# MLA prompt scores: rotary query parts repacked by SBUF-to-SBUF DMA into a 64-row layout, and the chunk mask moved from a matmul to a vector write

A Trainium2 kernel in raw Bass, reviewed for correctness before it was run.

## The reference

~~~python
import jax, jax.numpy as jnp
from jax import lax
import numpy as np
D_MODEL = 1024
BATCH = 1
SEQ = 512
DEPTH = 2
DEC_BATCH = 1
DEC_SEQ = 32
PAST_LEN = 1024
CHUNK = 64
Q_BLOCK = 128
D_PLE = 256
SB_HEADS = 8
SB_HEAD_DIM = 64
MLA_HEADS = 8
MLA_NOPE = 64
MLA_ROPE = 32
MLA_V = 64
KV_LORA = 128
D_FF = 2816
CONV_W = 3
ROPE_THETA = 10000.0
EPS = 1e-6
SB_W = SB_HEADS * SB_HEAD_DIM
MLA_QW = MLA_HEADS * (MLA_NOPE + MLA_ROPE)
MLA_OW = MLA_HEADS * MLA_V
IN_COLS = 3 * SB_W + MLA_QW + KV_LORA + MLA_ROPE + 2 * D_MODEL
SPLIT_POINTS = (SB_W, 2 * SB_W, 3 * SB_W, 3 * SB_W + MLA_QW, 3 * SB_W + MLA_QW + KV_LORA,
                3 * SB_W + MLA_QW + KV_LORA + MLA_ROPE, 3 * SB_W + MLA_QW + KV_LORA + MLA_ROPE + D_MODEL)
SB_SCALE = SB_HEAD_DIM ** -0.5
MLA_SCALE = (MLA_NOPE + MLA_ROPE) ** -0.5
kernel_name = 'stickbreak_mla_convffn_stream_step'
def rmsnorm(x, g):
    xf = x.astype(jnp.float32)
    y = xf * lax.rsqrt(jnp.mean(xf * xf, axis=-1, keepdims=True) + EPS)
    return (y * g.astype(jnp.float32)).astype(x.dtype)
def rope(x, pos):
    half = x.shape[-1] // 2
    freqs = jnp.power(ROPE_THETA, -jnp.arange(half, dtype=jnp.float32) / half)
    ang = pos.astype(jnp.float32)[:, None] * freqs[None, :]
    shape = (1, pos.shape[0]) + (1,) * (x.ndim - 3) + (half,)
    cos, sin = jnp.cos(ang).reshape(shape), jnp.sin(ang).reshape(shape)
    xf = x.astype(jnp.float32)
    x1, x2 = xf[..., :half], xf[..., half:]
    return jnp.concatenate([x1 * cos - x2 * sin, x1 * sin + x2 * cos], axis=-1).astype(x.dtype)
def sb_attend(q, k, v, q_pos, k_pos):
    z = jnp.einsum('bqhd,bkhd->bhqk', q, k).astype(jnp.float32) * SB_SCALE
    visible = k_pos[None, :] < q_pos[:, None]
    log_1mb = jnp.where(visible, jax.nn.log_sigmoid(-z), 0.0)
    suffix = lax.cumsum(log_1mb, axis=3, reverse=True) - log_1mb
    a = jnp.where(visible, jnp.exp(jax.nn.log_sigmoid(z) + suffix), 0.0)
    return jnp.einsum('bhqk,bkhd->bqhd', a.astype(v.dtype), v)
def mla_attend(q_lat, q_rope, c_kv, k_rope, q_pos, k_pos):
    s = (jnp.einsum('bqhl,bkl->bhqk', q_lat, c_kv).astype(jnp.float32)
         + jnp.einsum('bqhr,bkr->bhqk', q_rope, k_rope).astype(jnp.float32)) * MLA_SCALE
    visible = (k_pos[None, :] // CHUNK) <= (q_pos[:, None] // CHUNK)
    p = jax.nn.softmax(jnp.where(visible, s, -jnp.inf), axis=-1)
    return jnp.einsum('bhqk,bkl->bqhl', p.astype(c_kv.dtype), c_kv)
def sweep_query_blocks(fn, qs, q_pos):
    B, S = qs[0].shape[:2]
    nb = S // Q_BLOCK
    def to_blocks(a):
        return jnp.moveaxis(a.reshape((B, nb, Q_BLOCK) + a.shape[2:]), 1, 0)
    out = lax.map(lambda args: fn(args[0], args[1]),
                  (tuple(to_blocks(a) for a in qs), q_pos.reshape(nb, Q_BLOCK)))
    out = jnp.moveaxis(out, 0, 1)
    return out.reshape((B, S) + out.shape[3:])
def trunk_layer(x, p, pos, past, lw):
    (w_in, ckv_gain, w_uk, w_uv, w_proj_sb, w_proj_mla, w_out, g_pre_mix, g_post_mix,
     g_pre_ffn, g_post_ffn, w_up, conv_w, conv_b, w_down, w_ple_gate, w_ple_proj) = lw
    B, T, _ = x.shape
    h = rmsnorm(x, g_pre_mix)
    q_sb, k_sb, v_sb, q_mla, ckv, k_rope, gate_a, gate_b = jnp.split(h @ w_in, SPLIT_POINTS, axis=-1)
    q_sb = q_sb.reshape(B, T, SB_HEADS, SB_HEAD_DIM)
    k_sb = k_sb.reshape(B, T, SB_HEADS, SB_HEAD_DIM)
    v_sb = v_sb.reshape(B, T, SB_HEADS, SB_HEAD_DIM)
    q_mla = q_mla.reshape(B, T, MLA_HEADS, MLA_NOPE + MLA_ROPE)
    q_nope, q_rope = q_mla[..., :MLA_NOPE], rope(q_mla[..., MLA_NOPE:], pos)
    ckv = rmsnorm(ckv, ckv_gain)
    k_rope = rope(k_rope, pos)
    q_lat = jnp.einsum('bthn,lhn->bthl', q_nope, w_uk)
    if past is None:
        k_pos = pos
        conv_past = jnp.zeros((B, CONV_W - 1, 2 * D_FF), x.dtype)
        o_sb = sweep_query_blocks(lambda qs, qp: sb_attend(qs[0], k_sb, v_sb, qp, k_pos), (q_sb,), pos)
        o_lat = sweep_query_blocks(lambda qs, qp: mla_attend(qs[0], qs[1], ckv, k_rope, qp, k_pos),
                                   (q_lat, q_rope), pos)
    else:
        pk, pv, pc, pr, conv_past = past
        k_all = jnp.concatenate([pk, k_sb], axis=1)
        v_all = jnp.concatenate([pv, v_sb], axis=1)
        c_all = jnp.concatenate([pc, ckv], axis=1)
        r_all = jnp.concatenate([pr, k_rope], axis=1)
        k_pos = jnp.arange(pk.shape[1] + T, dtype=jnp.int32)
        o_sb = sb_attend(q_sb, k_all, v_all, pos, k_pos)
        o_lat = mla_attend(q_lat, q_rope, c_all, r_all, pos, k_pos)
    o_mla = jnp.einsum('bthl,lhv->bthv', o_lat, w_uv)
    y_a = o_sb.reshape(B, T, SB_W) @ w_proj_sb
    y_b = o_mla.reshape(B, T, MLA_OW) @ w_proj_mla
    mix = (jax.nn.sigmoid(gate_a) * y_a + jax.nn.sigmoid(gate_b) * y_b) @ w_out
    x = x + rmsnorm(mix, g_post_mix)
    u = rmsnorm(x, g_pre_ffn) @ w_up
    u_ext = jnp.concatenate([conv_past, u], axis=1)
    uc = conv_b
    for i in range(CONV_W):
        uc = uc + u_ext[:, i:i + T] * conv_w[i]
    gate, val = uc[..., :D_FF], uc[..., D_FF:]
    f = (jax.nn.gelu(gate, approximate=True) * val) @ w_down
    x = x + rmsnorm(f, g_post_ffn)
    x = x + jax.nn.sigmoid(x @ w_ple_gate) * (p @ w_ple_proj)
    new_conv = u_ext[:, -(CONV_W - 1):]
    return x, (k_sb, v_sb, ckv, k_rope, new_conv)
def setup_inputs(seed: int = 0) -> dict:
    key = jax.random.key(seed)
    ks = jax.random.split(key, 32)
    def nrm(k, shape, scale=1.0):
        return jax.random.normal(k, shape, jnp.float32) * scale
    def gain(k, n):
        return 1.0 + 0.01 * jax.random.normal(k, (DEPTH, n), jnp.float32)
    return {
        'x_prompt': nrm(ks[0], (BATCH, SEQ, D_MODEL)),
        'x_sample': nrm(ks[1], (DEC_BATCH, DEC_SEQ, D_MODEL)),
        'p_prompt': nrm(ks[2], (DEPTH, BATCH, SEQ, D_PLE)),
        'p_sample': nrm(ks[3], (DEPTH, DEC_BATCH, DEC_SEQ, D_PLE)),
        'cache_sb_k': nrm(ks[4], (DEPTH, DEC_BATCH, PAST_LEN, SB_HEADS, SB_HEAD_DIM)),
        'cache_sb_v': nrm(ks[5], (DEPTH, DEC_BATCH, PAST_LEN, SB_HEADS, SB_HEAD_DIM)),
        'cache_mla_ckv': nrm(ks[6], (DEPTH, DEC_BATCH, PAST_LEN, KV_LORA)),
        'cache_mla_krope': nrm(ks[7], (DEPTH, DEC_BATCH, PAST_LEN, MLA_ROPE)),
        'state_ffn_conv': nrm(ks[8], (DEPTH, DEC_BATCH, CONV_W - 1, 2 * D_FF)),
        'w_in': nrm(ks[9], (DEPTH, D_MODEL, IN_COLS), D_MODEL ** -0.5),
        'ckv_gain': gain(ks[10], KV_LORA),
        'w_uk': nrm(ks[11], (DEPTH, KV_LORA, MLA_HEADS, MLA_NOPE), KV_LORA ** -0.5),
        'w_uv': nrm(ks[12], (DEPTH, KV_LORA, MLA_HEADS, MLA_V), KV_LORA ** -0.5),
        'w_proj_sb': nrm(ks[13], (DEPTH, SB_W, D_MODEL), SB_W ** -0.5),
        'w_proj_mla': nrm(ks[14], (DEPTH, MLA_OW, D_MODEL), MLA_OW ** -0.5),
        'w_out': nrm(ks[15], (DEPTH, D_MODEL, D_MODEL), D_MODEL ** -0.5),
        'g_pre_mix': gain(ks[16], D_MODEL),
        'g_post_mix': gain(ks[17], D_MODEL),
        'g_pre_ffn': gain(ks[18], D_MODEL),
        'g_post_ffn': gain(ks[19], D_MODEL),
        'w_up': nrm(ks[20], (DEPTH, D_MODEL, 2 * D_FF), D_MODEL ** -0.5),
        'conv_w': nrm(ks[21], (DEPTH, CONV_W, 2 * D_FF), CONV_W ** -0.5),
        'conv_b': nrm(ks[22], (DEPTH, 2 * D_FF), 0.01),
        'w_down': nrm(ks[23], (DEPTH, D_FF, D_MODEL), D_FF ** -0.5),
        'w_ple_gate': nrm(ks[24], (DEPTH, D_MODEL, D_MODEL), D_MODEL ** -0.5),
        'w_ple_proj': nrm(ks[25], (DEPTH, D_PLE, D_MODEL), D_PLE ** -0.5),
    }
def reference(x_prompt, x_sample, p_prompt, p_sample, cache_sb_k, cache_sb_v, cache_mla_ckv,
              cache_mla_krope, state_ffn_conv, w_in, ckv_gain, w_uk, w_uv, w_proj_sb, w_proj_mla,
              w_out, g_pre_mix, g_post_mix, g_pre_ffn, g_post_ffn, w_up, conv_w, conv_b, w_down,
              w_ple_gate, w_ple_proj):
    T_p = x_prompt.shape[1]
    T_s = x_sample.shape[1]
    past_len = cache_sb_k.shape[2]
    pos_p = jnp.arange(T_p, dtype=jnp.int32)
    pos_s = past_len + jnp.arange(T_s, dtype=jnp.int32)
    xp, xs = x_prompt, x_sample
    st_p, st_s = [], []
    for i in range(DEPTH):
        lw = (w_in[i], ckv_gain[i], w_uk[i], w_uv[i], w_proj_sb[i], w_proj_mla[i], w_out[i],
              g_pre_mix[i], g_post_mix[i], g_pre_ffn[i], g_post_ffn[i], w_up[i], conv_w[i],
              conv_b[i], w_down[i], w_ple_gate[i], w_ple_proj[i])
        xp, sp = trunk_layer(xp, p_prompt[i], pos_p, None, lw)
        past = (cache_sb_k[i], cache_sb_v[i], cache_mla_ckv[i], cache_mla_krope[i], state_ffn_conv[i])
        xs, ss = trunk_layer(xs, p_sample[i], pos_s, past, lw)
        st_p.append(sp)
        st_s.append(ss)
    sbk_p = jnp.stack([s[0] for s in st_p])
    sbv_p = jnp.stack([s[1] for s in st_p])
    ckv_p = jnp.stack([s[2] for s in st_p])
    kr_p = jnp.stack([s[3] for s in st_p])
    conv_p = jnp.stack([s[4] for s in st_p])
    sbk_s = jnp.stack([s[0] for s in st_s])
    sbv_s = jnp.stack([s[1] for s in st_s])
    ckv_s = jnp.stack([s[2] for s in st_s])
    kr_s = jnp.stack([s[3] for s in st_s])
    conv_s = jnp.stack([s[4] for s in st_s])
    return (xp, xs, sbk_p, sbv_p, ckv_p, kr_p, conv_p, sbk_s, sbv_s, ckv_s, kr_s, conv_s)
_drawn_inputs = setup_inputs
def setup_inputs(seed=0):
    import zlib
    import numpy as np
    out = dict(_drawn_inputs(seed))
    spreads = {}
    factors = {'ckv_gain': 5.378,
     'g_pre_mix': 4.326,
     'g_post_mix': 5.427,
     'g_pre_ffn': 4.95,
     'g_post_ffn': 7.569,
     'conv_b': 5.256,
     'cache_mla_ckv': 3.387,
     'cache_mla_krope': 3.044}
    for name, (base, spread) in spreads.items():
        noise = np.random.default_rng([zlib.crc32(name.encode()), seed]).standard_normal(out[name].shape)
        drawn = base * np.exp(spread * noise) if base else spread * noise
        out[name] = __import__('jax').numpy.asarray(drawn.astype(out[name].dtype))
    for name, factor in factors.items():
        out[name] = (out[name] * factor).astype(out[name].dtype)
    return out
~~~

## The kernel before

This version passed the check below.

Parts that the change does not touch are left out, as marked.

~~~python
from contextlib import ExitStack
import concourse.bass as bass
import numpy as np
from concourse import mybir
F32 = mybir.dt.float32
F32R = mybir.dt.float32r
BF16 = mybir.dt.bfloat16
ALU = mybir.AluOpType
ACT = mybir.ActivationFunctionType
P = 128
DEPTH = 2
D = 1024
KT = D // P
SEQ, DEC, PAST = 512, 32, 1024
T = SEQ + DEC
HT = T // 2
QB = SEQ // P
CB = PAST // P
TAIL = T - P
SH, SD = 8, 64
MH, NOPE, ROPE, MV, LORA = 8, 64, 32, 64, 128
CHUNK = 64
DFF = 2816
FT = DFF // P
PLE = 256
EPS = 1e-6
SB_SCALE = SD ** -0.5
MLA_SCALE = (NOPE + ROPE) ** -0.5
NEG = -1e30
PAIRS = SH // 2
CW = KT * P
FFN_PARTS = [8, 8, 6]
SLOTS = 4
RW = 24448
CHUNKS = [("v", i) for i in range(4)] + [("c", 0), ("kr", 0), ("ukuv", 0)]
# ... lines 36 to 42 left out
FFN = _up(0) + _up(1) + _down(0) + _up(2) + _down(1) + _down(2)
CHUNKS += FFN + [(n, j) for j in range(KT) for n in ("pleg", "plep")]
CHUNK_AT = {c: n for n, c in enumerate(CHUNKS)}
STREAM = [("c", 0), ("kr", 0), ("q", 0), ("k", 0), ("v", 0), ("v", 1), ("q", 1), ("k", 1), ("ukuv", 0), ("qr", 0),
# ... lines 47 to 50 left out
MIXES = [("yb", 0), ("yb", 1), ("ga", 4), ("gb", 4), ("ya", 2), ("yb", 2), ("ga", 5), ("gb", 5), ("ya", 3), ("yb", 3),
# ... lines 52 to 56 left out
ST_AT = {c: n for n, c in enumerate(STREAM)}
CACHES = [c for c in STREAM if c[0] in ("K", "V", "CC")]
NST = len(STREAM)
LOADS = [sum(KT // 2 if STREAM[m % NST][0] in ("v", "pp") else 1 for m in range(n % SLOTS, n + 1, SLOTS))
# ... lines 61 to 69 left out
V_GPM, V_GQM, V_GPF, V_GQF = 0, KT, 2 * KT, 3 * KT
V_CW = 4 * KT
V_CB = V_CW + 3 * 2 * FT
V_CG = V_CB + 2 * FT
V_ST = V_CG + 1
NV = V_ST + 2 * 2 * FT + 1
C_ONES, C_ID = 0, P
C_TRI, C_NEG1 = 2 * P, 3 * P
C_MD, C_MM, C_MT, C_MS = 4 * P, 5 * P, 6 * P, 7 * P
NCONST = 9 * P
def _q_swap(n=32):
    return [(i + n // 2) % n for i in range(n)]
def build(nc, x_in, p_in, wstream, vec, kc, vc, cct, cc, krc, consts, trig,
          y_out, k_out, v_out, c_out, kr_out, conv_out):
    top = ExitStack()
    with top:
        def sb(name, shape, dt=F32, stack=top):
            return stack.enter_context(nc.sbuf_tensor(name, shape, dt))
        ps = top.enter_context(nc.psum_tensor("ps", [P, 8, 512], F32))
# ... lines 89 to 99 left out
        with ExitStack() as shared:
            R = sb("R", [P, RW], F32R, shared)
        RF = sb("RF", [P, RW])
        with ExitStack() as shared:
            Ar = sb("Ar", [P, KT * T], F32R, shared)
        A = sb("A", [P, KT * T])
# ... lines 106 to 116 left out
        xf = xT[:, :].rearrange("p k t -> p (k t)")
        def carve(buf, off, *dims):
            n = int(np.prod(dims))
            assert off + n <= buf.shape[1], (off, n)
# ... lines 121 to 133 left out
        ATW = 10 * P
# ... lines 135 to 146 left out
        krT = reg(b4 + 2 * PAIRS * P, 2, T)
        cT = reg(b4 + 2 * PAIRS * P + 2 * T, 2, T)
        b5 = b4 + 2 * PAIRS * P + 4 * T
        qr_smp = reg(b5, 2, 2, P)
        ql_smp = reg(b5 + 4 * P, 2, MH, DEC)
        ctok = reg(b5 + 4 * P + 2 * MH * DEC, 2, P)
        ukuv = reg(b5 + 6 * P + 2 * MH * DEC, 2, CW)
        mixin = reg(b + 2 * PAIRS * T, 2, KT, T)
        g_s = [reg(0, 2, 8, T), reg(16 * T, 2, 8, T)]
        p_s = reg(32 * T, 2, 2, T)
        ple = carve(RF, 36 * T, KT, T)
        qn = carve(Ar, 0, 2, 2, T)
        qr = carve(Ar, 4 * T, 2, 2, T)
        ct_s = [carve(Ar, 0, 2, PAST // 2), reg(b2, 2, PAST // 2)]
        cr_s = [ukT, reg(b4, 2, PAST // 2)]
        SW = PAST + DEC
        bt = carve(xf, 0, 2, SW)
        om = carve(xf, 2 * SW, 2, SW + 1)
        o_tok = carve(acc, 0, 2, 2 * P)
        rsum, negmax, top3 = small[:, 0:4], small[:, 4:8], small[:, 8:11]
        cos, sin = mix[:, 0, 0:T], mix[:, 1, 0:T]
        sq = [mix[:, 2, 0:T], mix[:, 3, 0:T]]
        tmp = [mix[:, 4, 0:T], mix[:, 5, 0:T]]
        kraw, vraw = sq
        craw, rope = acc[:, :], tmp
# ... lines 172 to 183 left out
        ZB = 4
        def z_view(n, w):
            return ps[:, ZB + 2 * (n % 2):ZB + 2 * (n % 2) + 2, 0:w]
        def bt_view(n, w):
# ... lines 188 to 190 left out
        def om_view(n, w, by=0):
            return om[:, n % 2, 0:2 * 513].rearrange("p (r c) -> p r c", r=2)[:, :, 512 + by - w:512 + by]
        def wide(ap):
            return ap.rearrange("p (r c) -> p r c", r=2)
        def at_view(x, qb):
            o = qb * (qb + 1) // 2 * P
            return at[:, x, :, o:o + P * (qb + 1)]
        def backward(ap, n):
            return ap[:, n - 1::-1]
        late = RF[:, 0:4 * P]
        start_sq = [A[:, j * T:(j + 1) * T] for j in range(KT)]
        R_POS, R_NEG, R_MLA, R_MAX = range(4)
        units = [("s", t, qb) for t in (0, 1) for qb in range(QB)] + [("S", 0, 0)]
        units += [("s", t, qb) for t in (2, 3) for qb in range(QB)] + [("S", 1, 0)]
        NS = len(units)
        units += [("m", t, qb) for t in range(PAIRS) for qb in range(QB)] + [("M", 0, 0), ("M", 1, 0)]
        NU = len(units)
        STEPS = NU + 1
        def start(br, t):
            return units.index((br, t, 0))
        def spread(tiles, quotas):
            quarters, plan = [(t, i) for t in tiles for i in range(4)], []
            for n in quotas:
                plan.append(quarters[:n])
                quarters = quarters[n:]
            assert not quarters
            return plan
        FILL = spread([("v", 1), ("q", 1), ("k", 1), ("qr", 0), ("v", 2), ("q", 2), ("k", 2), ("qr", 1), ("v", 3), ("q", 3), ("k", 3),
# ... lines 219 to 222 left out
        AFTER = {0: [("vt", 0)], 1: [("ct", 0)], 2: [("vt", 1)], 6: [("vt", 2)], 11: [("vt", 3)], 13: [("ukt", 0)], 14: [("ot", 0)],
                 15: [("kv", 0)], 20: [("kv", 1)], 21: [("ot", 1)], 22: [("ql", 0)], 24: [("kv", 2)], 26: [("ql", 1)],
                 28: [("kv", 3)], 30: [("ql", 2)], 32: [("ql", 3)]}
        AHEAD = {start(br, t) + d: [("pv" + h + br, t)] for br in "sm" for t in range(PAIRS) for h, d in (("a", 3), ("b", 5))}
# ... lines 227 to 237 left out
        EVENTS = []
# ... lines 239 to 274 left out
        UPPER = {("nm", 1): (6, 7), ("nm", 2): (4, 5), ("nm", 3): (6, 7), ("nm", 0): (6, 7), ("upg", 1): (6, 7),
                 ("pleg", 2): (4, 5), ("pleg", KT - 1): (4, 5), ("q", 0): (4, 5), ("k", 0): (6, 7)}
        PT, BANKS, BEFORE, FRESH = [], {}, {}, {}
# ... lines 278 to 292 left out
        AT = {t: n for n, t in enumerate(PT)}
# ... lines 294 to 301 left out
        ACT_ONLY = {"qr", "rt", "ukt", "sv", "nm", "out", "plep"}
        DVE_ONLY = {"c", "kr", "v", "ga", "gb", "ya", "yb", "upg", "upv"}
# ... lines 304 to 327 left out
        EARLY = [t for s in range(NS) for t, i in fills(s) if i == 3 and t[0] in ("ga", "gb")]
        LATE = [t for s in range(NS, STEPS) for t, i in fills(s) if i == 3 and t[0] in ("ga", "gb")]
        GATES = EARLY + LATE + [t for t in MIXES if t[0] in ("ga", "gb")]
        ROPES = {("kr", 0): 0, ("qr", 0): 1, ("qr", 1): 2}
        names = ("w_hi w_lo p_done act_read dve_read vec_in trig_in act_step dve_step "
                 "sq_done acc_done rstd_done xn_used rt_set c_sq k_scaled xn_hi xn_lo r_mul x_add sq2_done sq2_sum zeroed "
                 "v_st k_raw k_st "
                 "z_done w_done b_done r_done a_done at_tr at_hi at_lo "
                 "ones_set cache_used "
                 "x_st x_back c_hi c_lo c_st rope_done rope_hi rope_lo kr_st "
                 "m_neg e_done p_scaled sig "
                 "mi_raw mi_hi mi_lo conv0 tail_done conv2 gelu_done g_raw g_hi g_lo "
                 "p_in p_hi p_lo conv_st").split()
        with ExitStack() as st:
            pre = {n: st.enter_context(nc.semaphore(n)) for n in
                   ("con_in", "late_in", *(f"x_in{k}" for k in range(KT)), "c_in", "half_hi", "half_lo", "y_done0", "y_gate0", "y_raw0", "made", "eps_made", "squares", "added", "summed", "logs", "roots",
                    "y_st")}
            SS = [{n: st.enter_context(nc.semaphore(f"{n}_{l}")) for n in names} for l in range(DEPTH)]
            raw_in = [st.enter_context(nc.semaphore(f"raw_in{i}")) for i in range(SLOTS)]
            block = st.enter_context(nc.Block())
            @block.sync
            def _(sp_):
                first = wstream[0, CHUNK_AT[STREAM[0]]]
                sp_.dma_start(raw[:, 0, 1, 0:CW // 2], first[:, 0:CW // 2]).then_inc(pre["c_in"], 16)
                for k in range(KT):
                    sp_.dma_start(xT[:, k], x_in[k * P:(k + 1) * P]).then_inc(pre[f"x_in{k}"], 16)
                    if k == 0:
                        sp_.dma_start(raw[:, 0, 1, CW // 2:CW], first[:, CW // 2:CW]).then_inc(raw_in[0], 16)
                sp_.dma_start(raw[:, 1, 1], wstream[0, CHUNK_AT[STREAM[1]]]).then_inc(raw_in[1], 16)
                sp_.dma_start(con[:], consts[:, 0:2 * P]).then_inc(pre["con_in"], 16)
                sp_.dma_start(raw[:, 2, 1], wstream[0, CHUNK_AT[STREAM[2]]]).then_inc(raw_in[2], 16)
                sp_.dma_start(late, consts[:, C_MD:C_MD + 4 * P]).then_inc(pre["late_in"], 16)
                sp_.dma_start(mix[:, 0:2, 0:T], trig.rearrange("p (a t) -> p a t", a=2)).then_inc(SS[0]["trig_in"], 16)
                x_dram = y_out.rearrange("(k p) t -> p k t", p=P)
                for layer in range(DEPTH):
                    S, old = SS[layer], SS[layer - 1]
                    state = [3 if layer == 0 else 0]
                    def source(c):
# ... lines 366 to 376 left out
                        return wstream[layer, CHUNK_AT[c], :, 0:chunk_floats(c)]
                    def load_to(n):
                        while state[0] < n:
                            i = state[0]
# ... lines 381 to 389 left out
                                                  wstream[layer, CHUNK_AT[("v", k)]].rearrange("p (k f) -> p k f", k=2)[:, :, f]
                                                  ).then_inc(arrived, 16)
                            elif c[0] == "pp":
                                for i4 in range(KT // 2):
                                    sp_.dma_start(dst[:, i4 * PLE:(i4 + 1) * PLE],
                                                  wstream[layer, CHUNK_AT[("plep", KT // 2 * c[1] + i4)], :, 0:PLE]
                                                  ).then_inc(arrived, 16)
                            else:
                                if c[0] in ("K", "V"):
                                    dst = dst.rearrange("p (b n) -> p b n", b=CB if c[0] == "K" else CB // 2)
                                sp_.dma_start(dst, source(c)).then_inc(arrived, 16)
                            state[0] += 1
                    load_to(ST_AT[("out", 3)])
                    sp_.wait_ge(S["mi_raw"], KT)
                    if layer > 0:
                        sp_.wait_ge(S["x_st"], 16)
                    sp_.dma_start(xT[:], x_dram if layer > 0 else x_in.rearrange("(k p) t -> p k t", p=P)).then_inc(S["x_back"], 16)
                    sp_.dma_start(mix[:, 0:2, 0:T], p_in[layer].rearrange("(k p) t -> p k t", p=P)).then_inc(S["p_in"], 16)
                    load_to(ST_AT[("down", len(FFN_PARTS) - 1, 2)])
                    sp_.wait_ge(S["tail_done"], 2 * FT)
                    sp_.dma_start(conv_out[layer], ctail[:]).then_inc(S["conv_st"], 16)
                    if layer < DEPTH - 1:
                        load_to(ST_AT[("pleg", 5)])
                        sp_.wait_ge(S["r_mul"], 2 * KT)
                        sp_.wait_ge(S["xn_lo"], 3 * KT)
# ... lines 415 to 418 left out
                    if layer == DEPTH - 1:
                        for j in range(KT - 1):
                            sp_.wait_ge(S["dve_read"], dread(("pleg", j)))
                            sp_.dma_start(x_dram[:, j], xT[:, j]).then_inc(pre["y_st"], 16)
                        sp_.wait_ge(pre["y_raw0"], 1)
                        sp_.dma_start(x_dram[:, KT - 1, 0:HT], xT[:, KT - 1, 0:HT]).then_inc(pre["y_st"], 16)
                        sp_.wait_ge(S["dve_read"], dread(("pleg", KT - 1)))
# ... lines 426 to 428 left out
            def _(pool):
                for layer in range(DEPTH):
                    S, old = SS[layer], SS[layer - 1]
                    PINNED = {("ukuv", 0): ukuv, ("CT", 0): ct_s[0], ("CT", 1): ct_s[1], ("CR", 0): cr_s[0], ("CR", 1): cr_s[1]}
                    for c, ch in enumerate(STREAM):
# ... lines 434 to 437 left out
                        if layer == 0 and ch in STREAM[0:2]:
                            if c == 0:
                                pool.wait_ge(pre["c_in"], 16)
                            else:
                                pool.wait_ge(raw_in[1], 16)
                                pool.wait_ge(S["xn_lo"], KT - 1)
                            w = CW // 2
                            nc.gpsimd.tensor_copy(dst[:, 0, 0:w], part[:, 0:w]).then_inc(pre["half_hi"], 1)
                            pool.wait_ge(pre["half_hi"], c + 1)
                            nc.gpsimd.tensor_tensor(dst[:, 1, 0:w], part[:, 0:w], dst[:, 0, 0:w].bitcast(F32),
                                                    ALU.subtract).then_inc(pre["half_lo"], 1)
                            part = part[:, w:2 * w]
                            dst = dst[:, :, w:2 * w]
# ... lines 451 to 462 left out
                        if ch == ("q", 0):
                            if layer == 0:
                                pool.wait_ge(pre["added"], KT - 4)
                            else:
                                pool.wait_ge(S["xn_lo"], KT)
# ... lines 468 to 482 left out
            def _(act):
# ... lines 484 to 486 left out
                for k in range(KT):
                    act.wait_ge(pre[f"x_in{k}"], 16)
                    nc.scalar.activation(xn[:, 0, k], xT[:, k], ACT.Copy,
                                         scale=vv[:, V_GPM + k:V_GPM + k + 1]).then_inc(SS[0]["xn_hi"], 1)
                for k in range(KT):
                    nc.scalar.activation(start_sq[k], xT[:, k], ACT.Square).then_inc(pre["squares"], 1)
                act.wait_ge(pre["eps_made"], 1)
                act.wait_ge(pre["summed"], 1)
                nc.scalar.activation(halves(rstd[:]), ps[:, 6:8, 0:HT], ACT.Ln, bias=epsb[:],
                                     scale=1.0 / D).then_inc(pre["logs"], 1)
                act.wait_ge(pre["logs"], 1)
                nc.scalar.activation(rstd[:], rstd[:], ACT.Exp, scale=-0.5).then_inc(pre["roots"], 1)
                x_dram = y_out.rearrange("(k p) t -> p k t", p=P)
                for layer in range(DEPTH):
# ... lines 501 to 556 left out
                    def rope_raw(n, t):
                        z = tile(t)
                        act.wait_ge(S["rope_lo"], n)
                        if n == 1:
                            act.wait_ge(S["kr_st"], 16)
                        ac(halves(rope[0]), z, ACT.Copy).then_inc(S["act_read"], 1)
                    def rope_parts(n):
                        act.wait_ge(S["rope_done"], n + 1)
                        if n == 0:
                            act.dma_start(kr_out[layer], rope[0][0:ROPE]).then_inc(S["kr_st"], 16)
                            ac(krT[:, 0], rope[0], ACT.Copy).then_inc(S["rope_hi"], 1)
                        else:
                            for a in range(4):
                                ac(qr_smp[32 * a:32 * a + 32, 0, n - 1, DEC * a:DEC * a + DEC],
                                   rope[0][32 * a:32 * a + 32, SEQ:T], ACT.Copy)
                            ac(qr[:, 0, n - 1], rope[0], ACT.Copy).then_inc(S["rope_hi"], 1)
                    def vt_tile(t):
                        act.wait_ge(S["p_done"], AT[t] + 1)
                        z, new, f = bank(t), bank(t, 1)[0:DEC, 0:P], slice(t[1] * P, (t[1] + 1) * P)
                        ac(v_s[:, t[1] % 2, 0], z.rearrange("p (b l) -> p b l", l=P), ACT.Copy)
                        ac(v_tail[0:DEC, 0, t[1]], new, ACT.Copy)
                        ac(vraw[:, 0:SEQ], z, ACT.Copy)
                        ac(vtail[:], new, ACT.Copy).then_inc(S["act_read"], 1)
                        act.wait_ge(S["act_read"], aread(t))
                        act.dma_start(v_out[layer, 0:SEQ, f].rearrange("(b p) f -> p b f", p=P),
                                      vraw[:, 0:SEQ].rearrange("p (b f) -> p b f", f=P)).then_inc(S["v_st"], 16)
                        act.dma_start(v_out[layer, SEQ:T, f], vtail[:]).then_inc(S["v_st"], 16)
                    def pv_tile(t):
                        act.wait_ge(S["p_done"], AT[t] + 1)
                        o, q = (o_sb if t[0][3] == "s" else o_ml), slice(0, SEQ // 2) if t[0][2] == "a" else slice(SEQ // 2, SEQ)
                        for r in range(2):
                            ins = ac(o[64 * r:64 * r + 64, 0, t[1], q], bank(t)[64 * r:64 * r + 64, 256 * r:256 * r + 256], ACT.Copy)
                        ins.then_inc(S["act_read"], 1)
                    def qn_tile(t):
                        z = tile(t)
                        if t[1] >= 2:
                            act.wait_ge(S["z_done"], start("m", t[1] - 1))
                            act.wait_ge(S["p_done"], AT[("ql", t[1] - 2)] + 1)
                        ac(halves(qn[:, t[1] % 2, 0]), z, ACT.Copy).then_inc(S["act_read"], 1)
                    def gate(t):
                        act.wait_ge(S["dve_read"], dread(t))
                        ac(gate_at(t), gate_at(t), ACT.Sigmoid).then_inc(S["sig"], 1)
# ... lines 599 to 650 left out
                    def sigmoids(s):
# ... lines 652 to 657 left out
                        if br == "S":
                            ac(om[:, s % 2, PAST:SW], bank(tail(s))[:, 0:DEC], ACT.Sigmoid, scale=neg)
                            ac(wide(om[:, s % 2, 0:PAST]), z_view(s, 512), ACT.Sigmoid, scale=neg).then_inc(S["w_done"], 1)
                        else:
                            ac(om_view(s, w), z_view(s, w), ACT.Sigmoid, scale=neg).then_inc(S["w_done"], 1)
                        if br == "S":
                            ac(bank(tail(s))[:, 0:DEC], bank(tail(s))[:, 0:DEC], ACT.Sigmoid, scale=pos)
                            ac(z_view(s, 512), z_view(s, 512), ACT.Sigmoid, scale=pos).then_inc(S["b_done"], 1)
                        else:
                            ac(z_view(s, w), z_view(s, w), ACT.Sigmoid, scale=pos).then_inc(S["b_done"], 1)
                    def exponents(s):
                        br, t, qb = units[s]
# ... lines 670 to 682 left out
                    def weights_hi(n):
                        br, t, qb = units[n]
                        act.wait_ge(S["at_tr"], n + 1)
                        if br == "S":
                            act.wait_ge(S["p_done"], AT[("pvbs", 2 * t + 1)] + 1)
                            ac(aT_s[0:DEC, 0, PAST:PAST + P], bank(tail(n))[0:DEC, 0:P], ACT.Copy).then_inc(S["act_read"], 1)
                            ac(wide(aT_s[:, 0, 0:PAST]), z_view(n, 512), ACT.Copy).then_inc(S["at_hi"], 1)
                            return
                        if br == "M":
# ... lines 692 to 862 left out
            def _(dve):
                nc.vector.memset(rstd[:], 0.0)
                nc.vector.memset(epsb[:], EPS).then_inc(pre["eps_made"], 1)
                dve.wait_ge(SS[0]["vec_in"], 16)
                for k in range(KT):
                    dve.wait_ge(SS[0]["xn_hi"], k + 1)
                    nc.vector.scalar_tensor_tensor(xn[:, 1, k], xT[:, k], vv[:, V_GPM + k:V_GPM + k + 1], xn[:, 0, k].bitcast(F32),
                                                   ALU.mult, ALU.subtract).then_inc(SS[0]["xn_lo"], 1)
                dve.wait_ge(pre["con_in"], 16)
                nc.vector.tensor_copy(masks[:, 0], ident).then_inc(pre["made"], 1)
                for k in range(3, KT):
                    if k > 3:
                        dve.wait_ge(pre["added"], k - 3)
                    dve.wait_ge(pre["squares"], k + 1)
                    nc.vector.tensor_tensor(acc[:], start_sq[2] if k == 3 else acc[:], start_sq[k],
                                            ALU.add).then_inc(pre["added"], 1)
                dve.wait_ge(pre["late_in"], 16)
                nc.vector.tensor_copy(masks[:, 1:5].rearrange("p a b -> p (a b)"), late).then_inc(pre["made"], 1)
                for layer in range(DEPTH):
                    S, old = SS[layer], SS[layer - 1]
                    v = nc.vector
                    steps = [0]
                    def link(ins):
                        steps[0] += 1
                        ins.then_inc(S["dve_step"], 1)
# ... lines 888 to 902 left out
                    if layer == 0:
                        dve.wait_ge(pre["roots"], 1)
                    else:
                        dve.wait_ge(old["rstd_done"], 5)
# ... lines 907 to 943 left out
                    def rope_rotate(n, t):
                        if n == 0:
                            times_rstd(halves(rope[0]), t).then_inc(S["dve_read"], 1)
                            dve.wait_ge(S["dve_read"], dread(t))
                            dve.wait_ge(S["trig_in"], 16)
# ... lines 949 to 951 left out
                        link(v.tensor_tensor(rope[1], rope[1], sin, ALU.mult))
                        link(v.tensor_tensor(rope[0], rope[0], cos, ALU.mult))
                        v.tensor_tensor(rope[0], rope[0], rope[1], ALU.add).then_inc(S["rope_done"], 1)
                    def rope_low(n):
                        dve.wait_ge(S["rope_hi"], n + 1)
                        if n == 0:
                            lo(krT[:, 1], rope[0], krT[:, 0], "rope_lo")
                        else:
                            for a in range(4):
                                lo(qr_smp[32 * a:32 * a + 32, 1, n - 1, DEC * a:DEC * a + DEC],
                                   rope[0][32 * a:32 * a + 32, SEQ:T],
                                   qr_smp[32 * a:32 * a + 32, 0, n - 1, DEC * a:DEC * a + DEC], None)
                            lo(qr[:, 1, n - 1], rope[0], qr[:, 0, n - 1], "rope_lo")
                    def vt_tile(t):
                        dve.wait_ge(S["act_read"], aread(t))
                        lo(v_s[:, t[1] % 2, 1], bank(t).rearrange("p (b l) -> p b l", l=P), v_s[:, t[1] % 2, 0], None)
                        lo(v_tail[0:DEC, 1, t[1]], bank(t, 1)[0:DEC, 0:P], v_tail[0:DEC, 0, t[1]], "dve_read")
                    def pv_tile(t):
                        dve.wait_ge(S["act_read"], aread(t))
                        o, q = (o_sb if t[0][3] == "s" else o_ml), slice(0, SEQ // 2) if t[0][2] == "a" else slice(SEQ // 2, SEQ)
                        for r in range(2):
                            lo(o[64 * r:64 * r + 64, 1, t[1], q], bank(t)[64 * r:64 * r + 64, 256 * r:256 * r + 256],
                               o[64 * r:64 * r + 64, 0, t[1], q], "dve_read" if r else None)
                    def qn_tile(t):
                        dve.wait_ge(S["act_read"], aread(t))
# ... lines 977 to 1028 left out
                    def products(s):
# ... lines 1030 to 1045 left out
                        elif s == start("S", 0) + 2:
                            dve.wait_ge(S["ones_set"], 2)
                        v.tensor_tensor(bt_view(s, w), z_view(s, w), om_view(s, w, 1), ALU.mult).then_inc(S["a_done"], 1)
                    def maxima(s):
                        br, t, qb = units[s]
                        i = s % 2
                        dve.wait_ge(S["z_done"], s + 1)
                        if br == "M":
                            v.reduce_max(top3[:, 2:3], bank(tail(s))[:, 0:DEC], mybir.AxisListType.X)
                            link(v.reduce_max(top3[:, 0:2], z_view(s, 512), mybir.AxisListType.X))
                            link(v.reduce_max(negmax[:, 2 * i:2 * i + 1], top3[:, 0:3], mybir.AxisListType.X))
                            n = slice(2 * i, 2 * i + 1)
                        else:
                            n = slice(2 * i, 2 * i + 2)
                            link(v.reduce_max(negmax[:, n], z_view(s, P * (qb + 1)), mybir.AxisListType.X))
                        c = QB if br == "M" else qb
                        v.tensor_scalar(negmax[:, n], negmax[:, n], rtok[:, R_MAX, c:c + 1], None, ALU.mult).then_inc(S["m_neg"], 1)
                    def normalise(s):
                        br, t, qb = units[s]
                        i, w = s % 2, P * (qb + 1)
                        dve.wait_ge(S["e_done"], s - NS + 1)
                        dve.wait_ge(S["at_tr"], s - 1)
                        if br == "M":
                            link(v.tensor_tensor(rsum[:, 2 * i:2 * i + 1], rsum[:, 2 * i:2 * i + 1], rsum[:, 2 * i + 1:2 * i + 2], ALU.add))
                            link(v.reciprocal(rsum[:, 2 * i:2 * i + 1], rsum[:, 2 * i:2 * i + 1]))
                            v.tensor_scalar(bt[:, i, PAST:SW], bank(tail(s))[:, 0:DEC], rsum[:, 2 * i:2 * i + 1], None, ALU.mult)
                            v.tensor_scalar(wide(bt[:, i, 0:PAST]), z_view(s, 512), rsum[:, 2 * i:2 * i + 1], None,
# ... lines 1073 to 1135 left out
                    def gated_b(j):
                        t = ("yb", j)
                        dve.wait_ge(S["sig"], GATES.index(("gb", j)) + 1)
                        dve.wait_ge(S["p_done"], AT[t] + 1)
                        v.tensor_tensor(halves(tmp[1]), ptile(t), halves(gate_at(("gb", j))), ALU.mult).then_inc(S["dve_read"], 1)
                        dve.wait_ge(S["dve_read"], dread(t))
                        if j > 0:
# ... lines 1143 to 1263 left out
            def _(pe):
# ... lines 1265 to 1267 left out
                for layer in range(DEPTH):
                    S, old = SS[layer], SS[layer - 1]
                    PARTS = ((0, 0), (0, 1), (1, 0))
# ... lines 1271 to 1369 left out
                    def sample_scores(n, g):
# ... lines 1371 to 1381 left out
                        for p in range(2):
                            for i, (x, y) in enumerate(PARTS):
                                pe.matmul(z, q_smp[:, x, 2 * g + p], k_tail[:, y, 2 * g + p], start=(p == 0 and i == 0), stop=False)
                        pe.matmul(z, masks[:, 4], ident_b[:, P - DEC:P], start=False, stop=True).then_inc(S["z_done"], 1)
                    def turn(n):
                        br, t, qb = units[n]
# ... lines 1388 to 1404 left out
                    def sample_values(t):
# ... lines 1406 to 1408 left out
                        for kb in range(CB + 1):
                            for i, (x, y) in enumerate(PARTS):
# ... lines 1411 to 1416 left out
                                if kb % QB == 0 and i == 0:
                                    pe.wait_ge(S["w_lo"], ST_AT[c] + 1)
                                val = wsp[:, ring_slot(layer, c)].rearrange("p x (b f) -> p x b f", b=QB)[:, y, kb % QB]
                                mm = pe.matmul(bank(t)[:, 0:2 * P], aT_s[:, x, kb * P:(kb + 1) * P], val,
# ... lines 1421 to 1450 left out
                    def kv_tile(t):
                        banks_free(t)
                        p = slice(t[1] * P, (t[1] + 1) * P)
                        if t[1] == 0:
                            pe.wait_ge(S["w_lo"], ST_AT[("ukuv", 0)] + 1)
                            pe.wait_ge(S["act_read"], aread(("ukt", 0)))
                            pe.wait_ge(S["c_lo"], 1)
# ... lines 1458 to 1469 left out
                                mm = pe.matmul(bank(t, r)[:, 0:DEC], ukuv[64 * r:64 * r + 64, x, t[1] * P:(t[1] + 1) * P],
                                               qn[64 * r:64 * r + 64, t[1] % 2, y, SEQ:T], start=(i == 0), stop=(i == 2),
                                               skip_group_check=True)
                        mm.then_inc(S["p_done"], 1)
                    def ml_scores(n):
                        br, t, qb = units[n]
                        w, z = P * (qb + 1), z_view(n, P * (qb + 1))
                        pe.wait_ge(S["at_lo"], n - 1)
                        if br == "M":
                            latent_scores(n, t)
                            return
                        if n == NS:
                            pe.wait_ge(S["rope_lo"], 3)
                        if qb == 0:
                            pe.wait_ge(S["dve_read"], max(dread(("kv", t)), dread(("qn", t))))
                        for i, (x, y) in enumerate(PARTS):
                            for r in range(2):
                                pe.matmul(z[:, r], qn[64 * r:64 * r + 64, t % 2, x, qb * P:(qb + 1) * P],
                                          kn[64 * r:64 * r + 64, t % 2, y, 0:w], start=(i == 0), stop=False, skip_group_check=True)
                        for i, (x, y) in enumerate(PARTS):
                            for r in range(2):
                                a = 64 * (t % 2) + 32 * r
                                pe.matmul(z[:, r], qr[a:a + 32, x, t // 2, qb * P:(qb + 1) * P], krT[a:a + 32, y, 0:w],
                                          start=False, stop=False, tile_position=(a, 0), skip_group_check=True)
                        for r in range(2):
                            mm = pe.matmul(z[:, r, qb * P:w], ident_b, masks[:, 2], start=False, stop=True, skip_group_check=True)
                        mm.then_inc(S["z_done"], 1)
                    def latent_scores(n, g):
                        if g == 0:
                            pe.wait_ge(S["dve_read"], dread(("ql", PAIRS - 1)))
                            pe.wait_ge(S["w_lo"], ST_AT[("CT", 1)] + 1)
                        for c in (0, 1, 2):
                            if c == 2:
                                banks_free(tail(n))
                            z = ps[:, ZB + 2 * (n % 2) + c] if c < 2 else bank(tail(n))[:, 0:DEC]
                            for i, (x, y) in enumerate(PARTS):
                                pe.matmul(z, ql_smp[:, x, 4 * g:4 * g + 4], ct_s[c][:, y] if c < 2 else cT[:, y, SEQ:T],
                                          start=(i == 0), stop=False, skip_group_check=True)
# ... lines 1508 to 1511 left out
                    def uk_turn(t):
                        banks_free(t)
                        pe.wait_ge(S["w_lo"], ST_AT[("ukuv", 0)] + 1)
                        for x in range(2):
                            for p in range(PAIRS):
# ... lines 1517 to 1537 left out
                    if layer == 0:
                        project(("c", 0), ("c", 0), xn, KT, ready=("xn_lo", 0), ks=range(0, 4))
                        project(("c", 0), ("c", 0), xn, KT, ready=("xn_lo", 0), ks=range(4, KT))
                        pe.wait_ge(pre["con_in"], 16)
                        for k in range(2):
                            pe.wait_ge(pre["squares"], k + 1)
                            for h in range(2):
                                pe.matmul(ps[:, 6 + h, 0:HT], ones, start_sq[k][:, h * HT:(h + 1) * HT], start=(k == 0), stop=False,
                                          skip_group_check=True)
                        project(("kr", 0), ("kr", 0), xn, KT, ks=range(0, 4))
                        project(("kr", 0), ("kr", 0), xn, KT, ks=range(4, KT))
                        pe.wait_ge(pre["added"], KT - 3)
                        for h in range(2):
                            mm = pe.matmul(ps[:, 6 + h, 0:HT], ones, acc[:, h * HT:(h + 1) * HT], start=False, stop=True,
                                           skip_group_check=True)
                        mm.then_inc(pre["summed"], 1)
                    else:
                        together([("c", 0), ("kr", 0)], 0, late_sum)
# ... lines 1556 to 1561 left out
                    if layer == 0:
                        pe.wait_ge(pre["made"], 2)
                    for s in range(STEPS):
                        if s < NS:
# ... lines 1566 to 1592 left out
                    pe.wait_ge(S["at_lo"], NU)
                    pe.wait_ge(S["w_lo"], ST_AT[("CC", 0)] + 1)
                    c_tok, z = wsp[:, ring_slot(layer, ("CC", 0))], bank(("ol", 0))[:, 0:2 * P]
                    for kb in range(CB):
# ... lines 1597 to 1665 left out
def _shape_constants():
# ... lines 1667 to 1675 left out
    c[:, C_MS:C_MS + 2 * P] = np.tile(one, (1, SH))
# ... lines 1677 to 1683 left out
    trig = np.concatenate([np.tile(np.concatenate([cs, cs]), (4, 1)),
                           np.tile(np.concatenate([-sn, sn]), (4, 1))], axis=1).astype(np.float32)
    return c, trig
def _stream(w):
# ... lines 1688 to 1695 left out
    for n, c in enumerate(CHUNKS):
# ... lines 1697 to 1703 left out
        elif kind == "kr":
            a = tiles(np.tile(win[:, at["r"]:at["ga"]], (1, 4)))
# ... lines 1706 to 1729 left out
_W = ("w_in", "w_uk", "w_uv", "w_proj_sb", "w_proj_mla", "w_out", "w_up", "w_down", "w_ple_gate", "w_ple_proj")
def _feature_major(rows):
    return rows.reshape(-1, P).T
def kernel(**inputs):
# ... lines 1734 to 1746 left out
    ins = {
# ... lines 1748 to 1755 left out
        "krc": np.tile(rk, (1, 4, 1)),
# ... lines 1757 to 1763 left out
    for name, x in ins.items():
        x = np.ascontiguousarray(x)
        arrays[f"in_{name}"] = x
        args.append(nc.dram_tensor(f"in_{name}", x.shape, mybir.dt.from_np(x.dtype), kind="ExternalInput").ap())
    for name, shape in outs.items():
        args.append(nc.dram_tensor(f"out_{name}", shape, F32, kind="ExternalOutput").ap())
# ... lines 1770 to 1785 left out
~~~

## The change

The rotary part of the prompt MLA scores took three split-precision matmuls per head, each with only 32 contraction rows, plus one identity matmul per head for the chunk mask. The new version stages the rotated queries in the still unused half of `o_sb`. Eight DMAs then stack the high part above the low part of each head, so that one 64-row matmul against `krT`'s high part covers two of the three products and a 32-row matmul covers the third. The mask becomes a VectorE memset of the hidden corner in PSUM just before the row maximum, so PE issues fewer matmuls per unit.

~~~diff
--- before.py
+++ after.py
@@ -155,9 +155,12 @@
         g_s = [reg(0, 2, 8, T), reg(16 * T, 2, 8, T)]
         p_s = reg(32 * T, 2, 2, T)
         ple = carve(RF, 36 * T, KT, T)
         qn = carve(Ar, 0, 2, 2, T)
-        qr = carve(Ar, 4 * T, 2, 2, T)
+        qr = carve(Ar, 4 * T, PAIRS, SEQ)
+        qr_raw = o_sb[:, :, 2:4, 0:SEQ]
+        qr_to = carve(A, 4 * T, PAIRS, SEQ)
+        qr_from = carve(RF, 0, 2, PAIRS, T)[:, :, 2:4, 0:SEQ]
         ct_s = [carve(Ar, 0, 2, PAST // 2), reg(b2, 2, PAST // 2)]
         cr_s = [ukT, reg(b4, 2, PAST // 2)]
         SW = PAST + DEC
         bt = carve(xf, 0, 2, SW)
@@ -199,8 +202,9 @@
             return ap[:, n - 1::-1]
         late = RF[:, 0:4 * P]
         start_sq = [A[:, j * T:(j + 1) * T] for j in range(KT)]
         R_POS, R_NEG, R_MLA, R_MAX = range(4)
+        QR_MOVES = 16 * 8
         units = [("s", t, qb) for t in (0, 1) for qb in range(QB)] + [("S", 0, 0)]
         units += [("s", t, qb) for t in (2, 3) for qb in range(QB)] + [("S", 1, 0)]
         NS = len(units)
         units += [("m", t, qb) for t in range(PAIRS) for qb in range(QB)] + [("M", 0, 0), ("M", 1, 0)]
@@ -339,9 +343,9 @@
                  "mi_raw mi_hi mi_lo conv0 tail_done conv2 gelu_done g_raw g_hi g_lo "
                  "p_in p_hi p_lo conv_st").split()
         with ExitStack() as st:
             pre = {n: st.enter_context(nc.semaphore(n)) for n in
-                   ("con_in", "late_in", *(f"x_in{k}" for k in range(KT)), "c_in", "half_hi", "half_lo", "y_done0", "y_gate0", "y_raw0", "made", "eps_made", "squares", "added", "summed", "logs", "roots",
+                   ("con_in", "late_in", *(f"x_in{k}" for k in range(KT)), "c_in", "half_hi", "half_lo", "y_done0", "y_gate0", "y_raw0", "qr_in", "made", "eps_made", "squares", "added", "summed", "logs", "roots",
                     "y_st")}
             SS = [{n: st.enter_context(nc.semaphore(f"{n}_{l}")) for n in names} for l in range(DEPTH)]
             raw_in = [st.enter_context(nc.semaphore(f"raw_in{i}")) for i in range(SLOTS)]
             block = st.enter_context(nc.Block())
@@ -398,8 +402,15 @@
                                 if c[0] in ("K", "V"):
                                     dst = dst.rearrange("p (b n) -> p b n", b=CB if c[0] == "K" else CB // 2)
                                 sp_.dma_start(dst, source(c)).then_inc(arrived, 16)
                             state[0] += 1
+                    load_to(ST_AT[("gb", 0)])
+                    sp_.wait_ge(S["rope_lo"], 3)
+                    for e in range(2):
+                        for r in range(2):
+                            for x in range(2):
+                                sp_.dma_start(qr_to[64 * r + 32 * x:64 * r + 32 * x + 32, e:PAIRS:2],
+                                              qr_from[64 * e + 32 * r:64 * e + 32 * r + 32, x]).then_inc(pre["qr_in"], 16)
                     load_to(ST_AT[("out", 3)])
                     sp_.wait_ge(S["mi_raw"], KT)
                     if layer > 0:
                         sp_.wait_ge(S["x_st"], 16)
@@ -568,9 +579,9 @@
                         else:
                             for a in range(4):
                                 ac(qr_smp[32 * a:32 * a + 32, 0, n - 1, DEC * a:DEC * a + DEC],
                                    rope[0][32 * a:32 * a + 32, SEQ:T], ACT.Copy)
-                            ac(qr[:, 0, n - 1], rope[0], ACT.Copy).then_inc(S["rope_hi"], 1)
+                            ac(qr_raw[:, 0, n - 1], rope[0][:, 0:SEQ], ACT.Copy).then_inc(S["rope_hi"], 1)
                     def vt_tile(t):
                         act.wait_ge(S["p_done"], AT[t] + 1)
                         z, new, f = bank(t), bank(t, 1)[0:DEC, 0:P], slice(t[1] * P, (t[1] + 1) * P)
                         ac(v_s[:, t[1] % 2, 0], z.rearrange("p (b l) -> p b l", l=P), ACT.Copy)
@@ -582,8 +593,10 @@
                                       vraw[:, 0:SEQ].rearrange("p (b f) -> p b f", f=P)).then_inc(S["v_st"], 16)
                         act.dma_start(v_out[layer, SEQ:T, f], vtail[:]).then_inc(S["v_st"], 16)
                     def pv_tile(t):
                         act.wait_ge(S["p_done"], AT[t] + 1)
+                        if t[0] == "pvas" and t[1] == 2:
+                            act.wait_ge(pre["qr_in"], QR_MOVES * (layer + 1))
                         o, q = (o_sb if t[0][3] == "s" else o_ml), slice(0, SEQ // 2) if t[0][2] == "a" else slice(SEQ // 2, SEQ)
                         for r in range(2):
                             ins = ac(o[64 * r:64 * r + 64, 0, t[1], q], bank(t)[64 * r:64 * r + 64, 256 * r:256 * r + 256], ACT.Copy)
                         ins.then_inc(S["act_read"], 1)
@@ -960,9 +973,9 @@
                             for a in range(4):
                                 lo(qr_smp[32 * a:32 * a + 32, 1, n - 1, DEC * a:DEC * a + DEC],
                                    rope[0][32 * a:32 * a + 32, SEQ:T],
                                    qr_smp[32 * a:32 * a + 32, 0, n - 1, DEC * a:DEC * a + DEC], None)
-                            lo(qr[:, 1, n - 1], rope[0], qr[:, 0, n - 1], "rope_lo")
+                            lo(qr_raw[:, 1, n - 1], rope[0][:, 0:SEQ], qr_raw[:, 0, n - 1], "rope_lo")
                     def vt_tile(t):
                         dve.wait_ge(S["act_read"], aread(t))
                         lo(v_s[:, t[1] % 2, 1], bank(t).rearrange("p (b l) -> p b l", l=P), v_s[:, t[1] % 2, 0], None)
                         lo(v_tail[0:DEC, 1, t[1]], bank(t, 1)[0:DEC, 0:P], v_tail[0:DEC, 0, t[1]], "dve_read")
@@ -1056,8 +1069,9 @@
                             link(v.reduce_max(negmax[:, 2 * i:2 * i + 1], top3[:, 0:3], mybir.AxisListType.X))
                             n = slice(2 * i, 2 * i + 1)
                         else:
                             n = slice(2 * i, 2 * i + 2)
+                            link(v.memset(z_view(s, P * (qb + 1))[0:CHUNK, :, P * qb + CHUNK:P * (qb + 1)], NEG))
                             link(v.reduce_max(negmax[:, n], z_view(s, P * (qb + 1)), mybir.AxisListType.X))
                         c = QB if br == "M" else qb
                         v.tensor_scalar(negmax[:, n], negmax[:, n], rtok[:, R_MAX, c:c + 1], None, ALU.mult).then_inc(S["m_neg"], 1)
                     def normalise(s):
@@ -1478,22 +1492,20 @@
                         if br == "M":
                             latent_scores(n, t)
                             return
                         if n == NS:
-                            pe.wait_ge(S["rope_lo"], 3)
+                            pe.wait_ge(pre["qr_in"], QR_MOVES * (layer + 1))
                         if qb == 0:
                             pe.wait_ge(S["dve_read"], max(dread(("kv", t)), dread(("qn", t))))
                         for i, (x, y) in enumerate(PARTS):
                             for r in range(2):
                                 pe.matmul(z[:, r], qn[64 * r:64 * r + 64, t % 2, x, qb * P:(qb + 1) * P],
                                           kn[64 * r:64 * r + 64, t % 2, y, 0:w], start=(i == 0), stop=False, skip_group_check=True)
-                        for i, (x, y) in enumerate(PARTS):
+                        for y in range(2):
                             for r in range(2):
-                                a = 64 * (t % 2) + 32 * r
-                                pe.matmul(z[:, r], qr[a:a + 32, x, t // 2, qb * P:(qb + 1) * P], krT[a:a + 32, y, 0:w],
-                                          start=False, stop=False, tile_position=(a, 0), skip_group_check=True)
-                        for r in range(2):
-                            mm = pe.matmul(z[:, r, qb * P:w], ident_b, masks[:, 2], start=False, stop=True, skip_group_check=True)
+                                a = slice(64 * r, 64 * r + (32 if y else 64))
+                                mm = pe.matmul(z[:, r], qr[a, t, qb * P:(qb + 1) * P], krT[a, y, 0:w],
+                                               start=False, stop=(y == 1), tile_position=(64 * r, 0), skip_group_check=True)
                         mm.then_inc(S["z_done"], 1)
                     def latent_scores(n, g):
                         if g == 0:
                             pe.wait_ge(S["dve_read"], dread(("ql", PAIRS - 1)))
~~~

## The check

The check is the build for the chip, then a run in the instruction-level simulator with its race detector on. The run must end, and the outputs must be finite and agree with the reference within bounds. The ways it can end:

A. it passes
B. a data race: two accesses to the same memory (SBUF, PSUM or DRAM) that nothing orders, a PSUM bank conflict among them
C. a semaphore race: a wait that different increments can meet, or an increment or clear that is not ordered with a wait and can change what the wait sees
D. deadlock or hang: instructions wait on each other for ever, whether the build finds the cycle, the simulator stops, or the run times out
E. NaN or inf turns up in an output or on the way
F. wrong values: finite, but they differ from the reference by more than the check allows
G. a read of memory that was never written or still holds another tile's data, or an access out of bounds
H. the build refuses the kernel: no space, an operand or instruction that the hardware rules do not allow, or a check of the builder such as low-precision accumulation
I. the chip stops the program with an error

## The review, before the run

**Layout of the repack.** The old code read head (t, r) at partition `64 * (t % 2) + 32 * r`, index `t // 2`. The DMA source is `qr_from[64 * e + 32 * r : ... + 32, x]`, of shape [32, 2, 512], whose middle index is n-1. The destination `e:PAIRS:2` names tiles e and e+2, that is t = 2(n-1) + e. The mapping agrees for all eight moves.

The destination rows are hi at 64r..64r+31 and lo at 64r+32..64r+63. `krT` holds four copies, because the `"kr"` weights are tiled by 4. So y=0 with 64 rows gives hi·hi + lo·hi, and y=1 with 32 rows gives hi·lo. These are the same three products as `PARTS`.

**Sizes and dtypes.** `qr` spans 4T + 4·512 = 4224 of 4352 columns. The DMA uses the F32 aliases `A` and `RF`, so nothing is cast; the Trainium skill's page "DMA: Bandwidth & Descriptors" allows casts only from GpSimd. The copied bytes were already written as F32R by ACT and DVE. `qr_from` assumes that `o_sb` starts at column 0 of `R`; its definition is not shown. The alias of `R` with `RF` rests on the existing allocate, free, allocate pattern.

**Staging buffer `o_sb[:, :, 2:4, 0:SEQ]`.**
- Writers are ACT (`rope_hi`) and DVE (`rope_lo`). SP waits for `rope_lo` 3, which comes after both parts of both tiles.
- The next writer is `pvas` 2 on ACT, which waits for `qr_in`. DVE's low half follows through `act_read`, and `pvbs` 2 and tile 3 come later.
- The `ot` tiles are taken to use columns SEQ:T, outside the staged range.
- In layer 0, `late` covers `RF` columns 0..511, while staging starts at 2·544 = 1088.

**Destination in `A`.** The old `qr` owned 4T..8T and was complete by `rope_lo` 3. The new region lies inside that range and is written only after the same event, so earlier PE, ACT and DVE users are ordered through PE → ACT → DVE → SP. PE waits for `qr_in` at n == NS. That wait also carries `krT` and `qr_smp`, since the DMAs were issued after `rope_lo` 3.

**Semaphore.** Eight DMAs of 16 give 128 = `QR_MOVES` per layer. The waits are 128 and 256, always the full total, so no partial mix can meet them. Layer 1's moves start only after layer 0's consumers have passed.

**PSUM.** Each head r keeps its own bank. Row tiles are now always at 64r for bank r, where the old code also wrote a bank from other row groups. `start` is on the first `qn` product and `stop` on y == 1. The last matmul carries `z_done`.

**Mask.** Within a 128-query block, rows 0..63 must not see keys 64..127. The memset writes [0:64, both heads, P·qb+64 : P·(qb+1)] to -1e30, in fp32. It runs after `z_done`, and `link` places it before `reduce_max`. `exponents` is expected to follow `m_neg`. The maximum and the zero exponentials are as before.

**Deadlock, the least trusted place.** SP now stops at `rope_lo` 3 with only chunks before `("gb", 0)` loaded, and ACT stops at `pvas` 2 until SP is through. `FILL` puts `("qr", 1)` before v3, q3 and k3, so the rope needs no chunk at or after gb 0.

`start("s", 2)` is 9, so `pvas` 2 falls at step 12. `vt` 3 at step 11 forces qr 1 to finish by about step 10, which leaves roughly two steps for the rope on ACT and DVE.

The other direction is `load_to(("gb", 0))`, which must not need PE work that sits behind the blocked ACT. With four slots, its last load needs the chunk five before gb 0. That should be near v3 to k3, used by about step 12. PE is not held by ACT at once, but the exact stream lines and bank rotation are hidden.

**Build rules.** K=64 at rows 0 and 64, and K=32 at the same rows, are legal tile positions. One further semaphore brings the total to about 155. A rule on F32R operands written through an F32 alias is a small risk.

Chances: A 74%, B 5%, C 1%, D 9%, E 1%, F 4%, G 1%, H 4%, I 1%.

Forecast: A

## The result

The version read memory that it had not written, or went out of bounds.

~~~text
RuntimeError: Attempt to read data for sbuf tensor RF (id: 14) accessed memory that's potentially conflicting with
  - R (line 87, 
~~~

## The repair

A later version passed the same check. Against the failing version:

~~~diff
--- before.py
+++ after.py
@@ -152,20 +152,18 @@
         ctok = reg(b5 + 4 * P + 2 * MH * DEC, 2, P)
         ukuv = reg(b5 + 6 * P + 2 * MH * DEC, 2, CW)
         mixin = reg(b + 2 * PAIRS * T, 2, KT, T)
         g_s = [reg(0, 2, 8, T), reg(16 * T, 2, 8, T)]
         p_s = reg(32 * T, 2, 2, T)
         ple = carve(RF, 36 * T, KT, T)
         qn = carve(Ar, 0, 2, 2, T)
         qr = carve(Ar, 4 * T, PAIRS, SEQ)
         qr_raw = o_sb[:, :, 2:4, 0:SEQ]
-        qr_to = carve(A, 4 * T, PAIRS, SEQ)
-        qr_from = carve(RF, 0, 2, PAIRS, T)[:, :, 2:4, 0:SEQ]
         ct_s = [carve(Ar, 0, 2, PAST // 2), reg(b2, 2, PAST // 2)]
         cr_s = [ukT, reg(b4, 2, PAST // 2)]
         SW = PAST + DEC
         bt = carve(xf, 0, 2, SW)
         om = carve(xf, 2 * SW, 2, SW + 1)
         o_tok = carve(acc, 0, 2, 2 * P)
         rsum, negmax, top3 = small[:, 0:4], small[:, 4:8], small[:, 8:11]
         cos, sin = mix[:, 0, 0:T], mix[:, 1, 0:T]
         sq = [mix[:, 2, 0:T], mix[:, 3, 0:T]]
@@ -402,20 +400,20 @@
                                 if c[0] in ("K", "V"):
                                     dst = dst.rearrange("p (b n) -> p b n", b=CB if c[0] == "K" else CB // 2)
                                 sp_.dma_start(dst, source(c)).then_inc(arrived, 16)
                             state[0] += 1
                     load_to(ST_AT[("gb", 0)])
                     sp_.wait_ge(S["rope_lo"], 3)
                     for e in range(2):
                         for r in range(2):
                             for x in range(2):
-                                sp_.dma_start(qr_to[64 * r + 32 * x:64 * r + 32 * x + 32, e:PAIRS:2],
-                                              qr_from[64 * e + 32 * r:64 * e + 32 * r + 32, x]).then_inc(pre["qr_in"], 16)
+                                sp_.dma_start(qr[64 * r + 32 * x:64 * r + 32 * x + 32, e:PAIRS:2].bitcast(F32),
+                                              qr_raw[64 * e + 32 * r:64 * e + 32 * r + 32, x].bitcast(F32)).then_inc(pre["qr_in"], 16)
                     load_to(ST_AT[("out", 3)])
                     sp_.wait_ge(S["mi_raw"], KT)
                     if layer > 0:
                         sp_.wait_ge(S["x_st"], 16)
                     sp_.dma_start(xT[:], x_dram if layer > 0 else x_in.rearrange("(k p) t -> p k t", p=P)).then_inc(S["x_back"], 16)
                     sp_.dma_start(mix[:, 0:2, 0:T], p_in[layer].rearrange("(k p) t -> p k t", p=P)).then_inc(S["p_in"], 16)
                     load_to(ST_AT[("down", len(FFN_PARTS) - 1, 2)])
                     sp_.wait_ge(S["tail_done"], 2 * FT)
                     sp_.dma_start(conv_out[layer], ctail[:]).then_inc(S["conv_st"], 16)
~~~

## Which parts matter

Each of these was run through the same check:

- only the part of the repair at lines 411 to 412 (from `sp_.dma_start(qr_to[64 * r + 32 * x:64 * r + 32 * x + 32, e:PAIRS:2],`) of the failing version: passed the check

## Why

`R` and `RF` are two tensors meant to cover the same SBUF bytes. `R` is allocated as F32R inside a `with ExitStack() as shared:` block that ends at once, and `RF = sb("RF", [P, RW])` is allocated after it. `Ar` and `A` are made in the same way. The chip would see only addresses, but the simulator tracks which tensor the bytes belong to.

The run stopped at a hand-over where the change breaks that tracking:

1. ACT writes the high part of the rotated queries through `qr_raw[:, 0, n - 1]`, and DVE writes the low part through `qr_raw[:, 1, n - 1]`. `qr_raw` is a view of `o_sb`. The tool names `R` as the other party, so the bytes that the moves read belong to `R`; that `o_sb` lies in `R` is inferred from this and from the change.
2. SP passes `sp_.wait_ge(S["rope_lo"], 3)` and issues the eight moves.
3. Their source is `qr_from = carve(RF, 0, 2, PAIRS, T)[:, :, 2:4, 0:SEQ]`, so the read goes through `RF`. The simulator stops with "Attempt to read data for sbuf tensor RF (id: 14) accessed memory that's potentially conflicting with" and lists `R`.

The line number 87 in the message fits this. `ps` stands on line 88, so line 87 is the `return` of the helper `sb`, where `R` is allocated.

The wait and the written data are not the trouble. The read is refused because it uses a name other than the owner's. The older shared uses that are printed keep one name per value. `late` is filled by DMA through `RF` and read through `RF`. `start_sq` is written and read through `A`. A later write through the other name starts a new value and was accepted in the earlier version. Writing through one name and reading that value through the other appears in none of the printed lines of the earlier version.

The repair changes the two operands of `sp_.dma_start`. The source becomes `qr_raw[...].bitcast(F32)`, an F32 view of the tensor that owns the bytes. The destination becomes `qr[...].bitcast(F32)`, so the moves write through `Ar`, the tensor that PE reads as `qr[a, t, qb * P:(qb + 1) * P]`. The run of parts shows that these two lines alone pass. Deleting the definitions of `qr_to` and `qr_from` only removes unused names.

The `bitcast` keeps both sides F32. The Trainium skill's page "DMA: Bandwidth & Descriptors" says that a float32r destination always casts, and that casts belong to DMAs issued from GpSimd. SP therefore needs the F32 view on the destination. Leaving out the `bitcast` was not run.

For the checker this is a full cure, because the read now goes through the owner. No wait, count, shape or order was changed, so the repair adds no ordering that was missing. The layout, the mask write and the waits of the change stand, since they are unchanged in the passing version.

Three things stay open. Which of the eight moves stopped first is not printed, and the list of conflicting tensors is cut off after `R`. The old destination has the same form: it writes through `A` what PE reads through `Ar`. It would probably have been refused next, but repairing the source alone was not run. The offset 0 in `qr_from` matches `qr_raw` only if `o_sb` starts at column 0 of `R`, and its definition is left out.

## On a chip

If `o_sb` starts at column 0 of `R` and `RF` lies exactly over `R`, as the code intends, probably only the checker objects: both names then reach the same bytes, and the wait on `rope_lo` orders the read after the writes. If it starts elsewhere, the moves would fetch other data and the scores would be wrong. This rests on the code; nothing was run on a chip.

## The review in hindsight

The step that went wrong is "The alias of `R` with `RF` rests on the existing allocate, free, allocate pattern." It assumed that because the two names share bytes and the earlier version passed, a value written under one name may be read under the other. The review does not check whether the earlier version ever did that.

The printed code shows the convention. `late` is loaded and copied through `RF`, and `start_sq` is written and read through `A`. Where F32R bytes must be read as F32, the code uses a cast of the owning tensor: `dst[:, 0, 0:w].bitcast(F32)` on GpSimd and `xn[:, 0, k].bitcast(F32)` on VectorE. The new `qr_from` departs from this, with its writers on `R` and its reader on `RF`, and so does `qr_to`, written through `A` for a reader on `Ar`.

The review came near with "A rule on F32R operands written through an F32 alias is a small risk." It filed that under the build, looked at the destination rather than the source, and left G at 1%. The largest single share of its doubt, 9%, went to the deadlock, which the passing repair shows was not there. Its reading of the layout, the semaphore total and the mask held.

## What to carry to other kernels

When two tensors are laid over the same SBUF bytes, list for each value the name it is written under and the name it is read under; for a DMA source, as here, they must be the same tensor for this simulator. A pattern that passed with one name per value does not show that a value may cross from one name to the other. To see F32R bytes as F32, for example for a DMA from SP, take a `bitcast` of the owning tensor, as the passing version does.
